# A change to a kernel

A Trainium2 kernel in Tile. Each change is traced through the code before it is run; then its result is given, and at the end why.

## The inputs

From the reference program:

~~~python
D_MODEL = 2048
BATCH = 1
SEQ = 256
DEPTH = 1
N_MEM = 256
NORM_EPS = 1e-6
SSD_WIDTH = D_MODEL // 2
SSD_HEAD_DIM = 64
SSD_HEADS = SSD_WIDTH // SSD_HEAD_DIM
SSD_GROUPS = 2
SSD_HEADS_PER_GROUP = SSD_HEADS // SSD_GROUPS
SSD_STATE = 128
SSD_CONV = 4
SSD_CHUNK = 128
SSD_CONV_DIM = SSD_WIDTH + 2 * SSD_GROUPS * SSD_STATE
SSD_IN = SSD_WIDTH + SSD_CONV_DIM + SSD_HEADS
RWKV_WIDTH = D_MODEL - SSD_WIDTH
RWKV_HEAD_DIM = 64
RWKV_HEADS = RWKV_WIDTH // RWKV_HEAD_DIM
RWKV_DECAY_RANK = 96
RWKV_AAA_RANK = 96
RWKV_GATE_RANK = 256
RWKV_IN = 3 * RWKV_WIDTH + RWKV_DECAY_RANK + RWKV_AAA_RANK + RWKV_GATE_RANK
RWKV_LN_EPS = 64e-5
MIX_WIDTH = SSD_WIDTH + RWKV_WIDTH
D_IN = SSD_IN + RWKV_IN
XATTN_HEADS = 4
XATTN_HEAD_DIM = D_MODEL // XATTN_HEADS
D_FF = 4 * D_MODEL
N_Q_HEADS = 16
N_KV_HEADS = 2
HEAD_DIM = 64
Q_PER_KV = N_Q_HEADS // N_KV_HEADS
WINDOW = 128
BLOCK = 128
ATTN_WIDTH = N_Q_HEADS * HEAD_DIM
KV_WIDTH = N_KV_HEADS * HEAD_DIM
SSM_GROUP = 16
def setup_inputs(seed=0):
    out = dict(first_inputs(seed))
    for name, value in second_inputs(seed + 1).items():
        if name != "x":
            out[name + "_2"] = value
    return out
def setup_inputs(seed=0):
    import zlib
    import numpy as np
    out = dict(_drawn_inputs(seed))
    spreads = {}
    factors = {'ssd_conv_b': 5.883,
     'ssd_norm_g': 4.377,
     'rwkv_w2': 6.392,
     'rwkv_a0': 3.647,
     'rwkv_k_k': 4.021,
     'rwkv_k_a': 2.707,
     'rwkv_ln_w': 7.649,
     'rwkv_ln_b': 8.0,
     'norm_x_g': 8.0,
     'norm_mem_g': 8.0,
     'norm_ffn_g': 2.973,
     'attn_norm_g_2': 6.805,
     'b_in_2': 4.392,
     'attn_sinks_2': 17.051,
     'ssm_a_re_2': 64.0,
     'ssm_a_im_2': 30.192,
     'ssm_log_dt_2': 37.48,
     'ssm_b_re_2': 41.376,
     'ssm_b_im_2': 46.216,
     'ssm_c_re_2': 42.456,
     'ssm_c_im_2': 42.584,
     'b_glu_2': 8.0,
     'ffn_norm_g_2': 3.642,
     'conv_b_2': 5.382,
     'final_norm_g_2': 7.755}
    for name, (base, spread) in spreads.items():
        noise = np.random.default_rng([zlib.crc32(name.encode()), seed]).standard_normal(out[name].shape)
        drawn = base * np.exp(spread * noise) if base else spread * noise
        out[name] = __import__('jax').numpy.asarray(drawn.astype(out[name].dtype))
    for name, factor in factors.items():
        out[name] = (out[name] * factor).astype(out[name].dtype)
    return out
~~~

## The kernel

This version passes the check below. Parts that the changes do not touch are left out, as marked.

~~~python
import math
from contextlib import ExitStack
import numpy as np
import concourse.bass as bass
import concourse.tile as tile
from concourse import mybir
from concourse._compat import with_exitstack
F32 = mybir.dt.float32
F32R = mybir.dt.float32r
I32 = mybir.dt.int32
AF = mybir.ActivationFunctionType
ALU = mybir.AluOpType
AX = mybir.AxisListType
P = 128
S = 256
D = 2048
EPS = 1e-6
K0 = math.exp(-0.5)
RAW, AHEAD = 3, 4
NG, NM, NX = 42, 35, 6
NT, T2, NTM, KB = 6, 6, 8, 3
NMM, NMB, NMC = 4, 5, 7
WIDE = {"w_in": 8, "wk": 8, "w1": 16, "w2a": 4, "w2b": 4, "w2c": 2, "w_out2": 4, "w_up": 22, "w_da": 4, "w_db": 4}
LIVE, OL, LAT, XS = 4, 4, 0.28, 1.0
VM, VT, XM = 2, 1, 8
_rw = [(n, i) for i in range(8) for n in "krv"]
_sd = [("bc", i) for i in range(4)] + [("xs", i) for i in range(8)] + [("z", i) for i in range(8)]
IN_TILES = [("pw", 0), ("pa", 0), ("pg", 0), ("pg", 1)]
for _r, _s in zip(range(0, 24, 4), (None, 0, 4, 8, 12, 16)):
    IN_TILES += _rw[_r:_r + 4] + ([] if _s is None else _sd[_s:_s + 4])
def _blocks(widths, k):
    out, off = [], 0
    nk = k // P
    for w in widths:
        units, kc = [], 1024 // w
        for c in range(0, nk, kc):
            n = min(kc, nk - c)
            units.append((c, n, off))
            off += P * n * w
        out.append((w, units))
    return out, off
def _flat(w, widths):
    k = w.shape[0]
    nk = k // P
    parts, col = [], 0
    for width in widths:
        blk, kc = w[:, col:col + width].reshape(nk, P, width), 1024 // width
        for c in range(0, nk, kc):
            parts.append(np.ascontiguousarray(blk[c:c + kc].transpose(1, 0, 2)).reshape(-1))
        col += width
    return np.concatenate(parts)
CUT_D = [512] * 3 + [256, 128, 128]
CUT_IN = [512] + [256] * 20 + [512]
CUT_K = [256] * 8
CUT_O = [256] * 8
SEQ = [("w_in", range(len(CUT_IN))), ("wk", range(len(CUT_K))), ("wv", range(4)), ("w_outa", range(len(CUT_O))), ("w_outb", range(len(CUT_O))), ("wq", range(4)), ("wo", range(4)),
       ("w1", range(6)), ("w2a", range(4)), ("w1", range(6, 11)), ("w2b", range(4)),
       ("w1", range(11, 16)), ("w2c", range(len(CUT_D))), ("w_in2", range(12)), ("w_ba", range(4)),
       ("w_glu", range(2)), ("w_bs", range(4)), ("w_out2", range(4)), ("w_up", range(11)), ("w_da", range(4)),
       ("w_up", range(11, 22)), ("w_db", range(len(CUT_D)))]
WIDTHS = {
    "w_in": CUT_IN,
    "wk": CUT_K, "wv": [512] * 4, "w_outa": CUT_O, "w_outb": CUT_O, "wq": [512] * 4, "wo": [512] * 4,
    "w1": [512] * 16, "w2a": [512] * 4, "w2b": [512] * 4, "w2c": CUT_D,
    "w_in2": [512] * 11 + [256],
    "w_glu": [512] * 2, "w_ba": [512] * 4, "w_bs": [512] * 4, "w_out2": [512] * 4,
    "w_up": [512] * 22, "w_da": [512] * 4, "w_db": CUT_D,
}
KDIM = {
    "w_in": D, "wk": D, "wv": D, "w_outa": 1024, "w_outb": 1024, "wq": D, "wo": D, "w1": D, "w2a": 3072, "w2b": 2560, "w2c": 2560,
    "w_in2": D, "w_glu": 512, "w_ba": 1024, "w_bs": 512, "w_out2": D, "w_up": D, "w_da": 2816, "w_db": 2816,
}
VECS = [
    ("norm_mix_g", 16), ("norm_mem_g", 16), ("norm_x_g", 16), ("norm_ffn_g", 16), ("final_norm_g", 16),
    ("attn_norm_g_2", 16), ("ffn_norm_g_2", 16), ("final_norm_g_2", 16),
    ("mu_pw", 1), ("mu_pa", 1), ("mu_pg", 2), ("mu_r", 8), ("mu_k", 8), ("mu_v", 8),
    ("w0", 8), ("a0", 8), ("k_k", 8), ("k_a", 8), ("r_k", 8), ("ln_w", 8), ("ln_b", 8),
    ("conv_w", 48), ("conv_b", 12), ("ssd_d", 8), ("ssd_norm_g", 8),
    ("b_q", 8), ("b_k", 1), ("b_v", 1), ("b_u", 4), ("b_ga", 16), ("b_gs", 16),
    ("a_re", 16), ("a_im", 16), ("log_dt", 16), ("ssm_d", 4), ("b_glu", 8),
    ("conv2_w", 132), ("conv2_b", 44),
    ("dt_bias", 16), ("a_log", 16), ("sinks", 16),
]
VOFF, _o = {}, 0
for _n, _c in VECS:
    VOFF[_n] = _o
    _o += _c
NVEC = _o
def _cols(v):
    v = np.asarray(v).reshape(-1)
    n = -(-v.size // P) * P
    if n != v.size:
        v = np.concatenate([v, np.zeros(n - v.size, v.dtype)])
    return v.reshape(-1, P).T
def _consts():
    i = np.arange(P)
    cc = {}
    cc["ident"] = np.eye(P)
    le = (i[:, None] <= i[None, :]).astype(np.float32)
    lt = (i[:, None] < i[None, :]).astype(np.float32)
    cc["mk"] = np.concatenate([le, lt], 1)
    bo = np.kron(np.eye(2), np.ones((64, 64)))
    cc["bones"] = bo
    cc["bone2"] = np.kron(np.eye(2), np.ones((64, 1)))
    s = np.arange(2 * P)
    dist = i[:, None] + P - s[None, :]
    cc["dist"] = np.where((dist >= 0) & (dist < P), dist, 1e33)
    slopes = (2.0 ** (-8.0 * np.arange(1, 17, dtype=np.float32) / 16)).astype(np.float32)
    cc["nslope"] = np.tile(-slopes[None, :], (P, 1))
    return {k: np.ascontiguousarray(v, dtype=np.float32) for k, v in cc.items()}
CONSTS = _consts()
COFF, _o = {}, 0
for _n, _v in CONSTS.items():
    COFF[_n] = _o
    _o += _v.shape[1]
NCONST = _o
def host(inputs):
    a = {k: np.asarray(v) for k, v in inputs.items()}
    sq = {k: (v[0] if v.ndim > 1 and v.shape[0] == 1 else v) for k, v in a.items()}
    out = {}
    def tok(x):
        return np.ascontiguousarray(x.T.reshape(16, P, S).transpose(1, 0, 2)).reshape(P, 16 * S)
    out["x"] = tok(sq["x"])
    out["mem"] = tok(sq["mem"])
    w = sq["w_in"]
    z = lambda n: np.zeros((D, n), w.dtype)
    rb = 2576
    tile_of = lambda o, i: w[:, o + i * P:o + (i + 1) * P]
    src = {"pg": rb + 3264, "r": rb, "k": rb + 1024, "v": rb + 2048, "bc": 2048, "xs": 1024, "z": 0}
    cols = [np.concatenate([w[:, rb + 3072:rb + 3168], w[:, 2560:2576], z(16)], 1),
            np.concatenate([w[:, rb + 3168:rb + 3264], z(32)], 1)]
    cols += [tile_of(src[n], i) for n, i in IN_TILES[2:]]
    out["w_in"] = _flat(np.concatenate(cols, 1), WIDTHS["w_in"])
    for n, src in (("wk", "xattn_wk"), ("wv", "xattn_wv"), ("wq", "xattn_wq"), ("wo", "xattn_wo"), ("w1", "ffn_w1"),
                   ("w_out2", "w_out_2"), ("w_bs", "w_branch_ssm_2")):
        out[n] = _flat(sq[src], WIDTHS[n])
    out["w_outa"] = _flat(sq["w_out"][:1024], WIDTHS["w_outa"])
    out["w_outb"] = _flat(sq["w_out"][1024:], WIDTHS["w_outb"])
    out["w2a"] = _flat(sq["ffn_w2"][:3072], WIDTHS["w2a"])
    out["w2b"] = _flat(sq["ffn_w2"][3072:5632], WIDTHS["w2b"])
    out["w2c"] = _flat(sq["ffn_w2"][5632:], WIDTHS["w2c"])
    hperm = np.concatenate([np.concatenate([np.arange(h * 64, h * 64 + 64), np.arange((h + 8) * 64, (h + 8) * 64 + 64)])
                            for h in range(8)])
    w = sq["w_in_2"]
    b = sq["b_in_2"]
    out["w_in2"] = _flat(np.concatenate([w[:, 1024:1792], w[:, hperm], w[:, 1792:]], 1), WIDTHS["w_in2"])
    g = sq["w_glu_2"]
    bg = sq["b_glu_2"]
    gl, bgl = [], []
    for i in range(4):
        for o in (0, 512):
            gl.append(g[:, o + i * P:o + (i + 1) * P])
            bgl.append(bg[o + i * P:o + (i + 1) * P])
    out["w_glu"] = _flat(np.concatenate(gl, 1), WIDTHS["w_glu"])
    out["w_ba"] = _flat(sq["w_branch_attn_2"][hperm], WIDTHS["w_ba"])
    w = sq["w_up_2"]
    cols = []
    for i in range(22):
        cols += [w[:, 5632 + 256 * i:5632 + 256 * (i + 1)], w[:, 256 * i:256 * (i + 1)]]
    out["w_up"] = _flat(np.concatenate(cols, 1), WIDTHS["w_up"])
    out["w_da"] = _flat(sq["w_down_2"][:2816], WIDTHS["w_da"])
    out["w_db"] = _flat(sq["w_down_2"][2816:], WIDTHS["w_db"])
    mu = sq["rwkv_mu"]
    rep = lambda v: np.tile(np.asarray(v).reshape(1, -1), (P, 1))
    cw = sq["ssd_conv_w"].reshape(4, 1536)
    cb = sq["ssd_conv_b"]
    xperm = np.concatenate([np.arange(1024, 1536), np.arange(0, 1024)])
    vec = {n: _cols(sq[n]) for n in ("norm_mix_g", "norm_mem_g", "norm_x_g", "norm_ffn_g", "final_norm_g", "attn_norm_g_2",
                                     "ffn_norm_g_2", "final_norm_g_2", "ssd_norm_g")}
    vec.update(
        mu_pw=_cols(mu[3072:3168]), mu_pa=_cols(mu[3168:3264]), mu_pg=_cols(mu[3264:3520]),
        mu_r=_cols(mu[:1024]), mu_k=_cols(mu[1024:2048]), mu_v=_cols(mu[2048:3072]),
        conv_w=np.concatenate([_cols(cw[j][xperm]) for j in range(4)], 1), conv_b=_cols(cb[xperm]),
        ssd_d=_cols(np.repeat(sq["ssd_d"], 64)),
        b_q=_cols(b[:1024][hperm]), b_k=_cols(b[1024:1152]), b_v=_cols(b[1152:1280]), b_u=_cols(b[1280:1792]),
        b_ga=_cols(b[1792:3840]), b_gs=_cols(b[3840:5888]),
        a_re=_cols(sq["ssm_a_re_2"]), a_im=_cols(sq["ssm_a_im_2"]), log_dt=_cols(np.repeat(sq["ssm_log_dt_2"], 64)),
        ssm_d=_cols(sq["ssm_d_2"]), b_glu=_cols(np.concatenate(bgl)),
        conv2_w=np.concatenate([_cols(sq["conv_w_2"][j]) for j in range(3)], 1), conv2_b=_cols(sq["conv_b_2"]),
        dt_bias=rep(sq["ssd_dt_bias"]), a_log=rep(sq["ssd_a_log"]), sinks=rep(sq["attn_sinks_2"]),
    )
    for n in ("w0", "a0", "k_k", "k_a", "r_k", "ln_w", "ln_b"):
        vec[n] = _cols(sq["rwkv_" + n])
    out["vec"] = np.ascontiguousarray(np.concatenate([vec[n] for n, _ in VECS], 1))
    out["cst"] = np.concatenate(list(CONSTS.values()), 1)
    lora = np.stack([np.pad(sq["rwkv_w2"], ((0, 32), (0, 0))), np.pad(sq["rwkv_a2"], ((0, 32), (0, 0))),
                     sq["rwkv_g2"][:P], sq["rwkv_g2"][P:]], 1)
    out["lora"] = np.ascontiguousarray(lora.reshape(P, 4, 8, P).transpose(2, 0, 1, 3)).reshape(8, P, 4 * P)
    lane = np.arange(P)[:, None, None] % 32 // 8
    c, i = np.arange(8)[None, :, None], np.arange(32)[None, None, :]
    out["eye32"] = np.ascontiguousarray((i == 4 * c + lane).astype(np.float32)).reshape(P, 256)
    bl = np.zeros((2, P, 4, P), np.float32)
    cl = np.zeros((2, P, 16, 32), np.float32)
    for r, (bn, cn) in enumerate((("ssm_b_re_2", "ssm_c_re_2"), ("ssm_b_im_2", "ssm_c_im_2"))):
        bb, cc = sq[bn], sq[cn]
        for gg in range(32):
            i, e = gg // 2, gg % 2
            bl[r, 32 * (i % 4) + 16 * e:32 * (i % 4) + 16 * e + 16, i // 4, 64 * e:64 * e + 64] = bb[gg].T
            cl[r, 64 * e:64 * e + 64, i, 16 * e:16 * e + 16] = cc[gg].T
    out["s5b"] = np.ascontiguousarray(bl.transpose(1, 0, 2, 3)).reshape(P, -1)
    out["s5c"] = np.ascontiguousarray(cl.transpose(1, 0, 2, 3)).reshape(P, -1)
    return out
class Meter:
    FIXED = {"pe": 0.03, "dve": 0.07, "act": 0.09, "pool": 0.27}
    RATE = {"pe": 0.00167, "dve": 0.00105, "act": 0.00085, "pool": 0.00193}
    def __init__(self):
        self.clk = dict.fromkeys(self.FIXED, 0.0)
        self.t = 0.0
    def now(self):
        return self.clk["pe"]
    def charge(self, kind, n, dtype=F32):
        cost = self.FIXED[kind] + self.RATE[kind] * n if dtype == F32 else 0.000419 * n
        start = max(self.clk[kind], self.now())
        self.clk[kind] = start + cost
        self.t = max(self.t, start) + cost + LAT
class Metered:
    def __init__(self, meter, kind, eng):
        self.meter, self.kind, self.eng = meter, kind, eng
    def __getattr__(self, name):
        f = getattr(self.eng, name)
        if name == "dma_start":
            return f
        def call(o, *a, **k):
            self.meter.charge(self.kind, math.prod(o.shape[1:]), a[0].dtype if name == "matmul" else F32)
            return f(o, *a, **k)
        return call
class Engines:
    def __init__(self, nc, meter):
        self.sync = nc.sync
        self.vector, self.scalar = Metered(meter, "dve", nc.vector), Metered(meter, "act", nc.scalar)
        self.gpsimd, self.tensor = Metered(meter, "pool", nc.gpsimd), Metered(meter, "pe", nc.tensor)
class Late:
    def __init__(self, items, start):
        self.items, self.start = items, start
    def __getitem__(self, k):
        return self.items[self.start + k]
class Rows(dict):
    def __init__(self, net):
        super().__init__()
        self.net = net
    def __missing__(self, name):
        while name not in self:
            assert self.net.sides
            self.net.step(True)
        return self[name]
class Net:
    def __init__(self, ctx, tc, io):
        self.meter = Meter()
        self.tc, self.nc, self.io, self.ctx = tc, Engines(tc.nc, self.meter), io, ctx
        pool = lambda name, bufs, **k: ctx.enter_context(tc.tile_pool(name=name, bufs=bufs, **k))
# ... lines 251 to 257 left out
        self.mp = self.mctx.enter_context(tc.tile_pool(name="m", bufs=NM, side="right"))
        self.tp = pool("tmp", NT)
        self.sp = pool("small", 8)
        self.banks(NMM, "a")
        self.ready, self.raws, self.nraw, self.nunit = [], {}, 0, 0
        self.units, self.dmas = [], []
# ... lines 264 to 272 left out
    def banks(self, n, phase):
        if phase != "a":
            self.bankctx.close()
        self.bankctx = self.ctx.enter_context(ExitStack())
        pool = lambda name, bufs: self.bankctx.enter_context(self.tc.tile_pool(name=name + phase, bufs=bufs, space=bass.MemoryType.PSUM))
        if n < 7:
            self.ps, self.ps2, self.mmp = pool("ps", 6 - n), pool("pd", 1), pool("mm", n)
        else:
            self.ps, self.mmp = pool("ps", 8 - n), pool("mm", n)
    def g(self, name, dt=F32, shape=(P, S)):
        return self.gp.tile(list(shape), dt, tag="g", name=name)
    def m(self, name):
        return self.mp.tile([P, S], F32, tag="g", name=name)
    def tm(self, name):
        return self.tp.tile([P, S], F32, tag="tm", name=name, bufs=NTM)
    def t(self, name, dt=F32, shape=(P, S)):
        return self.tp.tile(list(shape), dt, tag="t", name=name)
    def t2(self, name):
        return self.t2p.tile([P, 512], F32, tag="t2", name=name)
    def pair(self, pl, name, dt=F32):
        return pl.tile([P, 2, S], dt, tag="p", name=name)
    def small(self, name, n, kind="s"):
        return self.sp.tile([P, n], F32, tag=f"{kind}{n}", name=name)
    def pst(self, name):
        return self.ps.tile([P, 512], F32, tag="ps", name=name)
    def pst2(self, name):
        t = self.ps2.tile([P, 2, 512], F32, tag="pd", name=name)
        return [t[:, 0], t[:, 1]]
    def tt(self, o, a, b, op, e=None):
        return (e or self.nc.vector).tensor_tensor(o, a, b, op=op)
    def mul(self, o, a, b, e=None):
        return self.tt(o, a, b, ALU.mult, e)
    def add(self, o, a, b, e=None):
        return self.tt(o, a, b, ALU.add, e)
    def sub(self, o, a, b, e=None):
        return self.tt(o, a, b, ALU.subtract, e)
    def stt(self, o, a, s, b, op0, op1):
        return self.nc.vector.scalar_tensor_tensor(o, a, s, b, op0=op0, op1=op1)
    def ts(self, o, a, s1, s2, op0, op1=ALU.bypass, e=None):
        return (e or self.nc.vector).tensor_scalar(o, a, s1, s2, op0=op0, op1=op1)
    def act(self, o, a, f, **k):
        return self.nc.scalar.activation(o, a, f, **k)
    def split(self, src, name, scale=None, pools=None):
        if pools is None or isinstance(pools, tuple):
            hi, lo = ((pl or self.gp).tile([P, S], F32R, tag="g", name=name + e) for e, pl in zip("hl", pools or (None, None)))
            out = hi, lo
        else:
            out = self.pair(pools, name, F32R)
            hi, lo = out[:, 0], out[:, 1]
        if scale is None:
            self.act(hi, src, AF.Copy)
            self.sub(lo, src, hi.bitcast(F32))
        else:
            self.act(hi, src, AF.Copy, scale=scale)
            self.stt(lo, src, scale, hi.bitcast(F32), ALU.mult, ALU.subtract)
        return out
    def beside(self, mms):
        for n, (o, a, b, first, last) in enumerate(mms):
            ins = self.nc.tensor.matmul(o, a, b, start=first, stop=last)
            if n:
                self.tc.keep_in_program_order(ins)
    def side(self, gen, hop=0.0):
        self.sides.append([self.meter.t, gen, hop])
    def step(self, force=False):
        mt, keep = self.meter, self.meter.t
        if force and self.sides:
            mt.clk["pe"] = min([e[0] for e in self.sides if e[0] > mt.now()], default=mt.now())
        for e in list(self.sides):
            if e[0] <= mt.now():
                mt.t = max(e[0], mt.now())
                try:
                    next(e[1])
                    e[0] = mt.t + e[2]
                except StopIteration:
                    self.sides.remove(e)
        mt.t = keep
    def limited(self, kind, n, gen):
        while self.busy.get(kind, 0) >= n:
            yield
        self.busy[kind] = self.busy.get(kind, 0) + 1
        yield from gen
        self.busy[kind] -= 1
    def drain(self):
        while self.sides:
            self.step(True)
    def fetch(self, upto, between=None):
        while self.nraw < min(upto, len(self.units)):
            dn, db, dw, dc, dm, off = self.units[self.nraw]
            raw = self.rawp.tile([P, 1024], F32, tag="raw", name=f"raw_{dn}_{db}_{dc}")
            src = self.io[dn][off:off + P * dm * dw].rearrange("(p f) -> p f", p=P)
            for a, b in self.pieces(self.nraw, dm, dw):
                self.nc.sync.dma_start(raw[:, a:b], src[:, a:b])
                if between:
                    between.pop()()
            self.raws[self.nraw] = raw
            self.nraw += 1
    def pieces(self, unit, m, width):
        return [(k * width, (k + 1) * width) for k in range(m)] if unit == 0 else [(0, m * width)]
    def prep(self, between=None):
        if self.nunit == len(self.units):
            return
        name, b, width, c0, m, _ = self.units[self.nunit]
        self.fetch(self.nunit + RAW)
        self.meter.t = self.meter.now()
        raw = self.raws.pop(self.nunit)[:, :m * width]
        wh = self.whp.tile([P, 1024], F32R, tag="wh", name=f"wh_{name}_{b}_{c0}")[:, :m * width]
        wl = self.wlp.tile([P, 1024], F32R, tag="wl", name=f"wl_{name}_{b}_{c0}")[:, :m * width]
        for a, e in self.pieces(self.nunit, m, width):
            self.nc.scalar.copy(wh[:, a:e], raw[:, a:e])
            self.sub(wl[:, a:e], raw[:, a:e], wh[:, a:e].bitcast(F32))
            if between:
                between.pop()()
        self.nunit += 1
        v = lambda x: x.rearrange("p (k n) -> p k n", k=m)
        self.ready.append((name, b, c0, m, v(wh), v(wl), self.meter.t))
    def gemm(self, name, acts, evac, blocks=None, moving_w=False, hook=None):
        nc, mt = self.nc, self.meter
        widths = WIDTHS[name]
        nk = KDIM[name] // P
        cnt = 0
        for blk in (range(len(widths)) if blocks is None else blocks):
            width = widths[blk]
            wide = blk < WIDE.get(name, 0)
            base = sum(widths[:blk]) // P
            nt = 2 if moving_w else width // P
            pss = [self.mmp.tile([P, 512], F32, tag="mm", name=f"mm_{name}_{blk}_{i}") for i in range(nt)]
            for c in range(0, nk, 1024 // width):
                rn, rb, c0, m, wh, wl, t = self.ready.pop(0)
                mt.clk["pe"] = max(mt.now(), t)
                assert (rn, rb, c0) == (name, blk, c)
                for n in range(nt):
                    s = slice(n * P, (n + 1) * P)
                    for k in range(m):
                        while acts[c + k] is None:
                            self.step(True)
                        pair = not isinstance(acts[c + k], tuple)
                        hi, lo = (acts[c + k][:, 0], acts[c + k][:, 1]) if pair else acts[c + k]
                        first, last = c + k == 0, c + k == nk - 1
                        if moving_w:
                            o = pss[n]
                            ops = ((o, hi[:, s], wl[:, k]), (o, lo[:, s], wh[:, k]), (o, hi[:, s], wh[:, k]))
                        else:
                            o = pss[n][:, :S]
                            if pair and wide:
                                both = acts[c + k].rearrange("p a n -> p (a n)")
                                ops = ((pss[n], wh[:, k, s], both), (o, wl[:, k, s], hi))
                                if last:
                                    ops = ops[::-1]
                            else:
                                ops = ((o, wh[:, k, s], hi), (o, wh[:, k, s], lo), (o, wl[:, k, s], hi))
                        for q, (o, a, b) in enumerate(ops):
                            nc.tensor.matmul(o, a, b, start=first and q == 0, stop=last and q == len(ops) - 1)
                    mt.t = mt.now()
                    if c0 + m == nk:
                        if moving_w:
                            evac(blk, n, pss[n])
                        else:
                            o = pss[n][:, :S]
                            if wide:
                                f = self.tm(f"fold{name}{base + n}")
                                self.act(f, pss[n][:, S:], AF.Copy)
                                self.add(f, f, o)
                                o = f
                            evac(base + n, o)
                    self.step()
                if hook:
                    hook(cnt)
                self.prep()
                cnt += 1
    def rsqrt_small(self, v, n, name, kind="s", e=None):
        nc = self.nc
        t = self.small(name + "t", n, kind)
        y = self.small(name + "y", n, kind)
        nc.vector.tensor_single_scalar(t.bitcast(I32), v.bitcast(I32), 1, op=ALU.arith_shift_right)
        self.ts(y.bitcast(I32), t.bitcast(I32), -1.0, float(0x5F3759DF), ALU.mult, ALU.add)
        self.ts(v, v, -0.5, None, ALU.mult, e=e)
        for _ in range(3):
            self.mul(t, y, y, e)
            self.mul(t, t, v, e)
            if e is None:
                self.stt(y, t, 1.5, y, ALU.add, ALU.mult)
            else:
                self.ts(t, t, 1.5, None, ALU.add, e=e)
                self.mul(y, y, t, e)
        return y
    def col_sums(self, acc, name, pt=None):
        pt = self.pst(name) if pt is None else pt
        accs = acc if isinstance(acc, list) else [acc]
        for c in range(2):
            for k, a in enumerate(accs):
                self.nc.tensor.matmul(pt[:, c:c + 1], a[:, c * P:(c + 1) * P], self.ones, start=k == 0, stop=k == len(accs) - 1)
        return pt
    def bcast(self, col, name, pt=None):
        pt = self.pst(name) if pt is None else pt
        for c in range(2):
            self.nc.tensor.matmul(pt[:, c * P:(c + 1) * P], col[:, c:c + 1].broadcast_to((P, P)), self.ident,
                                  start=True, stop=True)
        return pt[:, :S]
    def rms_col(self, acc, n, eps, name, pt=None, e=None):
        kind = "s" if pt is None else "n"
        pt = self.col_sums(acc, name + "ss") if pt is None else self.col_sums(acc, name, pt)
        v = self.small(name + "v", 2, kind)
        self.ts(v, pt[:, 0:2], 1.0 / n, eps, ALU.mult, ALU.add)
        return self.rsqrt_small(v, 2, name, kind, e)
    def norm_rows(self, acc, n, eps, name, wait=1):
        for _ in range(wait):
            yield
        pt = self.pst(name + "ss") if name == "in" else self.mmp.tile([P, 512], F32, tag="mm", name=name + "ss")
        self.C[name] = self.rms_col(acc, n, eps, name, pt)
        if wait:
            yield
        self.R[name] = self.row(self.C[name], "row_" + name, pt[:, S:])
        yield
    def row(self, col, name, pt=None):
        r = self.rowp.tile([P, S], F32, tag="row", name=name)
        self.act(r, self.bcast(col, name + "b", pt), AF.Copy)
        return r
    def v(self, name, i=0, n=1):
        o = VOFF[name] + i
        return self.vec[:, o:o + n]
    def c(self, name, a=0, b=None):
        o = COFF[name]
        return self.cst[:, o + a:o + (CONSTS[name].shape[1] if b is None else b)]
    def shift_mix(self, ut, mu, i, out, rows=P):
        self.act(out, ut[:rows, 4:260], AF.Copy, scale=self.half["1-" + mu][:rows, i:i + 1])
        self.stt(out, ut[:rows, 3:259], self.v(mu, i)[:rows], out, ALU.mult, ALU.add)
    def utile(self, ps, rB, name):
        ut = self.up.tile([P, 260], F32, tag="u", name=name)
        self.nc.gpsimd.memset(ut[:, 0:4], 0.0)
        self.mul(ut[:, 4:260], ps, rB)
        return ut
    def rwkv_prep(self, i, ur, uk, uv, qd):
        nc = self.nc
        st = qd[i] = {}
        r, k, v = (self.m(f"{n}{i}") for n in "rkv")
        self.shift_mix(uk, "mu_k", i, k)
        self.shift_mix(ur, "mu_r", i, r)
        self.shift_mix(uv, "mu_v", i, v)
        yield
        while i > self.outs + LIVE:
            yield
        lo = self.g(f"lora{i}")
        nc.sync.dma_start(lo, self.io["lora"][i][:, 0:S])
        lws = self.split(lo, f"lora{i}")
        yield
        pt = self.pst(f"wa{i}")
        for a, x in enumerate((self.th, self.pa)):
            self.hilo(pt[:, a * S:(a + 1) * S], [w[:96, a * P:(a + 1) * P] for w in lws], x)
        sg, ic = self.t(f"sg{i}"), self.t(f"ic{i}")
        self.act(sg, pt[:, :S], AF.Tanh, scale=0.5, bias=self.half["w0"][:, i:i + 1])
        self.act(ic, pt[:, S:], AF.Tanh, scale=0.5, bias=self.half["a0"][:, i:i + 1])
        cs = self.csp.tile([P, 2, 129], F32, tag="cs", name=f"cs{i}")
        e1 = self.csp.tile([P, 2, 129], F32, tag="cs", name=f"e1{i}")
        nc.gpsimd.memset(cs[:, :, 0:1], 0.0)
        for c in range(2):
            nc.vector.tensor_tensor_scan(cs[:, c, 1:], self.onesf, sg[:, c * P:(c + 1) * P], 0.0, op0=ALU.add, op1=ALU.add)
        yield
        bm = self.small(f"bm{i}", 4)
        self.ts(bm[:, 0:2], cs[:, :, 64], K0 / 2, None, ALU.mult)
        self.ts(bm[:, 2:4], cs[:, :, 64], -K0 / 2, None, ALU.mult)
        sc = self.scp.tile([P, 1], F32, tag="sc", name=f"sc{i}")
        self.sub(sc, cs[:, 0, 64:65], cs[:, 0, 128:129])
        self.sub(sc, sc, cs[:, 1, 64:65])
        e2 = self.t(f"e2{i}")
        for c in range(2):
            self.act(e1[:, c], cs[:, c], AF.Exp, scale=-K0 / 2, bias=bm[:, c:c + 1])
            self.act(e2[:, c * P:(c + 1) * P], cs[:, c, 1:], AF.Exp, scale=K0 / 2, bias=bm[:, 2 + c:3 + c])
        self.act(sc, sc, AF.Exp, scale=K0 / 2)
        kq = self.t(f"kq{i}")
        self.act(kq, k, AF.Square, scale=self.v("k_k", i))
        ka, be, al, rh = (self.g(f"{n}{i}") for n in ("ka", "be", "al", "rh"))
        w = lambda a: a.rearrange("p (c t) -> p c t", c=2)
        self.stt(w(al), w(k), self.v("k_k", i), e1[:, :, :P], ALU.mult, ALU.mult)
        self.stt(be, ic, 1.0, e2, ALU.add, ALU.mult)
        self.stt(be, k, self.v("k_k", i), be, ALU.mult, ALU.mult)
        k2 = self.t(f"k2{i}")
        self.ts(k2, ic, -1.0, self.half["k_a"][:, i:i + 1], ALU.add, ALU.mult)
        self.stt(k2, k2, 1.0, k, ALU.add, ALU.mult)
        yield
        pt = self.pst(f"ss{i}")
        for c in range(2):
            nc.tensor.matmul(pt[:, 2 * c:2 * c + 2], kq[:, c * P:(c + 1) * P], self.c("bone2"), start=True, stop=True)
        nn = self.nnp.tile([P, 4], F32, tag="nn", name=f"nn{i}")
        self.ts(nn, pt[:, 0:4], 1e-24, -2.0, ALU.max, ALU.mult)
        nc.vector.reciprocal(nn, nn)
        self.mul(ka, k2, e2)
        self.mul(w(rh), w(r), e1[:, :, 1:])
        q = self.t(f"q{i}")
        self.stt(q, r, self.v("r_k", i), k2, ALU.mult, ALU.mult)
        qh, ql = self.halves(self.t(f"qh{i}", F32R), self.t(f"ql{i}", F32R), q)
        yield
        pb = self.pst(f"pb{i}")
        nc.tensor.matmul(pb[:, :S], self.bones, qh, start=True, stop=False)
        nc.tensor.matmul(pb[:, :S], self.bones, ql, start=False, stop=True)
        bon = self.g(f"bon{i}")
        self.mul(bon, pb[:, :S], v)
        vt = self.g(f"vt{i}")
        for c in range(2):
            nc.tensor.transpose(pb[:, S + c * P:S + (c + 1) * P], v[:, c * P:(c + 1) * P], self.ident)
        self.act(vt, pb[:, S:], AF.Copy)
        yield
        ga = [self.g(f"ga{i}{h}") for h in range(2)]
        pts = self.pst2(f"gb{i}")
        rows = [slice(64 * h, 64 * h + 64) for h in range(2)]
        ch = [slice(c * P, (c + 1) * P) for c in range(2)]
        self.beside([(pts[h][:, cc], be[rows[h], cc], al[rows[h], cc], True, True) for cc in ch for h in range(2)])
        for h in range(2):
            for c, cc in enumerate(ch):
                self.stt(ga[h][:, cc], pts[h][:, cc], nn[:, 2 * c + h:2 * c + h + 1], self.c("mk", P), ALU.mult, ALU.mult)
        st.update(ka=ka, be=be, al=al, rh=rh, vt=vt, ga=ga, bon=bon, sc=sc, nn=nn)
        yield
    def rwkv_inv(self, qn, qd):
        nc = self.nc
        gp = nc.gpsimd
        iv = lambda n: self.ivp.tile([P, 1024], F32, tag="iv", name=f"{n}{qn}")
        Dt = iv("D")
        d4 = Dt.rearrange("p (c g h) -> p c g h", g=4, h=8)
        for i in (2 * qn, 2 * qn + 1):
            for h in range(2):
                for q in range(4):
                    s = slice(32 * q, 32 * q + 32)
                    o = (i % 2) * 4 + 2 * h
                    src = qd[i]["ga"][h].rearrange("p (c t) -> p t c", c=2)[s, 32 * q:32 * q + 32]
                    gp.tensor_copy(d4[s, :, 0, o:o + 2], src)
        gp.tensor_copy(d4[:, :, 1:], d4[:, :, 0:1].broadcast_to((P, 32, 3, 8)))
        for _ in range(3):
            yield
        L = iv("L")
        nc.vector.transpose(L, Dt)
        small = lambda n: self.ivp.tile([P, 256], F32, tag="ivt" + n, name=f"{n}{qn}", bufs=1)
        T, W = small("T"), small("W")
        nc.sync.dma_start(W, self.io["eye32"])
        w3 = W.rearrange("p (c i) -> p c i", i=32)
        for k in range(31, 0, -1):
            c0 = k // 4
            n = 8 - c0
            t3 = T[:, :n * k].rearrange("p (c i) -> p c i", i=k)
            self.mul(t3, L[:, 32 * k:32 * k + k].unsqueeze(1).broadcast_to((P, n, k)),
                     w3[:, c0:, k:k + 1].broadcast_to((P, n, k)), gp)
            self.add(w3[:, c0:, :k], w3[:, c0:, :k], t3, gp)
        for _ in range(4):
            yield
        Q, M = iv("Q"), iv("M")
        j3 = lambda a, n: a.rearrange("p (j c) -> p j c", c=n)
        m3 = j3(M, P)
        Md, MdT, Wc, Y1, Z64 = Q[:, :256], Q[:, 256:512], Q[:, 512:768], T, Q[:, 512:]
        d, z64 = j3(Md, 32), j3(Z64, 64)
        self.tc.keep_in_program_order(nc.vector.transpose(Wc, W))
        nc.vector.tensor_copy(d, Wc.rearrange("p (t o) -> p o t", o=8))
        nc.vector.transpose(MdT, Md)
        gp.memset(M, 0.0)
        gp.memset(Q[:64, 512:], 0.0)
        yield
        blk = [slice(32 * q, 32 * q + 32) for q in range(4)]
        lo, hi = slice(0, 64), slice(64, P)
        gs = [qd[i]["ga"][h][:, c * P:(c + 1) * P] for i in (2 * qn, 2 * qn + 1) for h in range(2) for c in range(2)]
        c32 = [slice(32 * j, 32 * j + 32) for j in range(8)]
        c64 = [slice(64 * j, 64 * j + 64) for j in range(8)]
        pts = self.pst2(f"ia{qn}")
        self.beside([(pts[q // 2][blk[q + 1], c32[j]], gs[j][blk[q], blk[q + 1]], MdT[blk[q], c32[j]], True, True)
                     for j in range(8) for q in (0, 2)])
        self.act(Y1[blk[1]], pts[0][blk[1], :256], AF.Copy)
        nc.vector.tensor_copy(Y1[blk[3]], pts[1][blk[3], :256])
        for q in range(4):
            self.act(m3[blk[q], :, blk[q]], d[blk[q]], AF.Copy)
        for q in range(2):
            gp.tensor_copy(z64[blk[q], :, blk[q]], j3(MdT, 32)[blk[q]])
        yield
        pts = self.pst2(f"ib{qn}")
        self.beside([(pts[q // 2][blk[q], c32[j]], Y1[blk[q + 1], c32[j]], Md[blk[q + 1], c32[j]], True, True)
                     for j in range(8) for q in (0, 2)])
        self.beside([(pts[0][blk[1], c32[j]], Md[blk[1], c32[j]], Y1[blk[1], c32[j]], True, True) for j in range(8)])
        self.act(z64[blk[1], :, blk[0]], j3(pts[0][blk[1], :256], 32), AF.Copy)
        nc.vector.tensor_copy(m3[blk[0], :, blk[1]], j3(pts[0][blk[0], :256], 32))
        nc.vector.tensor_copy(m3[blk[2], :, blk[3]], j3(pts[1][blk[2], :256], 32))
        yield
        pt = self.pst(f"ic{qn}")
        self.beside([(pt[hi, c64[j]], gs[j][lo, hi], Z64[lo, c64[j]], True, True) for j in range(8)])
        self.act(Z64[hi], pt[hi], AF.Copy)
        yield
        pt = self.pst(f"id{qn}")
        self.beside([(pt[lo, c64[j]], Z64[hi, c64[j]], m3[hi, j, hi], True, True) for j in range(8)])
        nc.vector.tensor_copy(m3[lo, :, hi], j3(pt[lo], 64))
        qd["inv"] = m3
    def rwkv_out(self, i, qd):
        nc = self.nc
        st = qd[i]
        ka, be, al, rh, vt, nn, inv = (st["ka"], st["be"], st["al"], st["rh"], st["vt"], st["nn"], qd["inv"])
        hq = (i % 2) * 4
        yt = ka
        h64 = lambda h: slice(64 * h, 64 * h + 64)
        pt = self.pst(f"kt{i}")
        nc.tensor.transpose(pt[:, :P], ka[:, :P], self.ident)
        nc.tensor.transpose(pt[:, P:S], be[:, :P], self.ident)
        kbt = self.gp.tile([P, S], F32, tag="kb", name=f"kbt{i}", bufs=KB)
        self.act(kbt[:, :P], pt[:, :P], AF.Copy)
        self.mul(kbt[:, P:].rearrange("p (h j) -> p h j", h=2), pt[:, P:S].rearrange("p (h j) -> p h j", h=2),
                 nn[:, 0:2].unsqueeze(2).broadcast_to((P, 2, 64)))
        s0 = None
        for c in range(2):
            cc = slice(c * P, (c + 1) * P)
            gks = []
            pts = self.pst2(f"gkp{i}{c}")
# ... lines 676 to 731 left out
        pt = self.pst(f"yT{i}")
# ... lines 733 to 744 left out
    def ssd_conv(self, j, ps, rB):
        ut = self.utile(ps, rB, f"uc{j}")
        w = lambda tap: self.half["conv_w"][:, tap * 12 + j:tap * 12 + j + 1]
        y = self.tm(f"cv{j}")
        self.act(y, ut[:, 4:260], AF.Identity, scale=w(3), bias=self.half["conv_b"][:, j:j + 1])
        for tap in (2, 1, 0):
            self.stt(y, ut[:, 1 + tap:257 + tap], w(tap), y, ALU.mult, ALU.add)
        o = self.m(f"xbc{j}")
        self.silu2(o, y)
        return o
    def silu2(self, o, y):
        self.act(o, y, AF.Tanh)
        self.stt(o, o, 1.0, y, ALU.add, ALU.mult)
    def ssd(self, u0):
        nc = self.nc
        s1 = self.ssdp
        sm = lambda n, k=32: s1.tile([P, k], F32, tag=n, name="ssd_" + n)
        pt = self.pst("dtT")
# ... lines 763 to 784 left out
        pt = self.pst("cs")
# ... lines 786 to 792 left out
        pt = self.pst("csT")
        for c in range(2):
            nc.tensor.transpose(pt[:16, c * P:(c + 1) * P], pcs[:, 16 * c:16 * c + 16], self.ident)
        csh, csl, one = (s1.tile([P, k], F32R, tag=n, name="ssd_" + n) for n, k in (("csh", S), ("csl", S), ("one", 16)))
# ... lines 797 to 804 left out
        pt = self.pst("cb")
# ... lines 806 to 809 left out
        cb = s1.tile([P, 4, P], F32, tag="cb", name="cbm")
        self.mul(cb, pt.rearrange("p (a b) -> p a b", a=4), tri.unsqueeze(1).broadcast_to((P, 4, P)))
        yield
        pt = self.pst("bt")
# ... lines 814 to 889 left out
    def sq_acc(self, acc, src, first, scale=None, e=None):
        kw = {} if scale is None else {"scale": scale}
        sq = acc if first else self.tm("sq")
        self.act(sq, src, AF.Square, **kw)
        if not first:
            self.add(acc, acc, sq, e)
    def hilo(self, o, a, b, first=True, last=True):
        (ah, al), (bh, bl) = a, b
        for q, (x, y) in enumerate(((ah, bh), (ah, bl), (al, bh))):
            self.nc.tensor.matmul(o, x, y, start=first and q == 0, stop=last and q == 2)
    def halves(self, hi, lo, src):
        self.act(hi, src, AF.Copy)
        self.sub(lo, src, hi.bitcast(F32))
        return hi, lo
    def xattn(self, h):
# ... lines 905 to 908 left out
        pt = self.pst(f"sc{h}")
# ... lines 910 to 923 left out
        pt = self.pst(f"pT{h}")
# ... lines 925 to 927 left out
        ph, pl = self.halves(*(self.t2p.tile([P, 2, S], F32R, tag="t2", name=f"pT{h}{e}") for e in "hl"),
                             pt.rearrange("p (a m) -> p a m", a=2))
        vs = [[self.halves(*(self.tp.tile([P, S], F32R, tag="tm", name=f"vs{h}{mt}{a}{e}", bufs=NTM) for e in "hl"), self.vtok[h][mt][a])
# ... lines 931 to 989 left out
        pt = self.pst(f"wo{i}")
# ... lines 991 to 995 left out
    def cell(self, name, dt=F32):
        if self.ncell % 16 == 0:
            self.cells = self.g(f"cells{self.ncell // 16}")
        o = 16 * (self.ncell % 16)
        self.ncell += 1
        c = self.cells[:, o:o + 16]
        return c if dt == F32 else c.bitcast(dt)
    def exp_exact(self, x):
        T = self.cell
# ... lines 1005 to 1024 left out
    def s5_setup(self):
        nc = self.nc
        T = self.cell
        are, aim, ldt = self.v("a_re", 0, 16), self.v("a_im", 0, 16), self.v("log_dt", 0, 16)
# ... lines 1029 to 1088 left out
        self.s5mag = self.s5p.tile([P, 16], F32, tag="mag", name="mag")
# ... lines 1090 to 1093 left out
        self.czr = self.s5p.tile([P, 16, 32], F32, tag="czr", name="czr")
        self.czi = self.s5p.tile([P, 16, 32], F32, tag="czi", name="czi")
# ... lines 1096 to 1109 left out
        for b in range(2):
            c = self.s5p.tile([P, 16, 16], F32, tag=f"ct{b}", name=f"ct{b}")
            s = self.s5p.tile([P, 16, 16], F32, tag=f"st{b}", name=f"st{b}")
# ... lines 1113 to 1140 left out
        tmp = lambda n: self.tm(f"{n}{i}")
# ... lines 1142 to 1204 left out
def tile_net(ctx, tc, io, out):
    m = Net(ctx, tc, io)
    nc = m.nc
    pool = lambda name, bufs: ctx.enter_context(tc.tile_pool(name=name, bufs=bufs))
    m.rowp = pool("row", 2)
    m.t2p = pool("t2", T2)
    m.vec = m.cp.tile([P, NVEC], F32, tag="vec", name="vec")
    m.cst = m.cp.tile([P, NCONST], F32, tag="cst", name="cst")
    m.ident = m.c("ident")
    m.ones = m.cp.tile([P, 1], F32, tag="ones", name="ones")
    m.onesf = m.cp.tile([P, P], F32, tag="onesf", name="onesf")
    nc.gpsimd.memset(m.ones, 1.0)
    nc.gpsimd.memset(m.onesf, 1.0)
    R, C = m.R, m.C
    mixctx = ExitStack()
    mpool = lambda name, bufs: mixctx.enter_context(tc.tile_pool(name=name, bufs=bufs))
# ... lines 1221 to 1227 left out
        def __init__(self, src, gain, name, early):
            self.src, self.gain, self.name, self.early = src, gain, name, early
            self.acts, self.acc, self.raw = [None] * 16, m.m("acc" + name), {}
        def load(self, k):
            if k < 16:
                self.raw[k] = xt = (m.m if self.early else m.tm)(f"{self.name}{k}")
                nc.sync.dma_start(xt, io[self.src][:, k * S:(k + 1) * S])
        def split(self, k):
            if k < 16:
                xt = self.raw.pop(k)
                self.acts[k] = m.split(xt, f"{self.name}s{k}", scale=self.gain[:, k:k + 1], pools=m.ap)
                if self.early:
                    self.raw[k] = xt
                else:
                    self.square(k, xt)
        def square(self, k, xt):
            m.sq_acc(self.acc, xt, k == 0)
            if k == 15:
                m.side(m.norm_rows(self.acc, D, EPS, self.name, 0))
    gmix = m.cp.tile([P, 16], F32, tag="gmix", name="gmix")
# ... lines 1248 to 1251 left out
    warm = m.cp.tile([P, 1], F32, tag="warm", name="warm")
# ... lines 1253 to 1271 left out
    def halves():
        for n, w in (("w0", 8), ("a0", 8), ("k_a", 8), ("conv_w", 48), ("conv_b", 12)):
            m.half[n] = t = m.cp.tile([P, w], F32, tag="half_" + n, name="half_" + n)
            m.ts(t, m.v(n, 0, w), 0.5, None, ALU.mult, e=nc.gpsimd)
        for n, w in (("mu_pw", 1), ("mu_pa", 1), ("mu_pg", 2), ("mu_r", 8), ("mu_k", 8), ("mu_v", 8)):
            m.half["1-" + n] = t = m.cp.tile([P, w], F32, tag="1-" + n, name="om_" + n)
            m.ts(t, m.v(n, 0, w), -1.0, 1.0, ALU.mult, ALU.add, e=nc.gpsimd)
    def hook_in(cnt):
        nonlocal ms
        if cnt == 2:
            nc.sync.dma_start(m.cst, io["cst"])
            m.bones = m.cp.tile([P, P], F32R, tag="bones", name="bonesr")
# ... lines 1284 to 1306 left out
    def quarter(q, qd):
        while len([1 for i in (2 * q, 2 * q + 1) if "bon" in qd.get(i, {})]) < 2:
            yield
        while m.outs < 2 * (q - 1):
            yield
        yield from m.limited("inv", 1, m.rwkv_inv(q, qd))
        for i in (2 * q, 2 * q + 1):
            m.side(m.limited("out", OL, m.rwkv_out(i, qd)))
    def evac_in(n, ps):
        rB = R["in"]
        kind, i = IN_TILES[n]
        if kind == "pw":
# ... lines 1319 to 1322 left out
            m.th = m.halves(*(m.mp.tile([P, S], F32R, tag="g", name="th" + e)[:96] for e in "hl"), d[:96])
            m.side(m.ssd(u0), XS)
        elif kind == "pa":
# ... lines 1326 to 1328 left out
            m.pa = m.halves(*(m.mp.tile([P, S], F32R, tag="g", name="pa" + e)[:96] for e in "hl"), d[:96])
# ... lines 1330 to 1355 left out
    def evac_k(n, ps):
        m.kT[n] = m.m(f"kT{n}")
        m.mul(m.kT[n], ps, R["mem"])
    m.gemm("wk", ms.acts, evac_k)
    m.vtok = [[None, None] for _ in range(4)]
    def evac_v(blk, mt, ps):
        tl = []
        for a in range(2):
            o = (m.m if blk < VM else m.tm if blk == VT else m.g)(f"v{blk}{mt}{a}")
            m.ts(o, ps[:, a * S:(a + 1) * S], C["mem"][:, mt:mt + 1], None, ALU.mult)
            tl.append(o)
        m.vtok[blk][mt] = tl
    mix, xin, freed = [None] * 16, [None] * 16, 0
    def hook_wv(cnt):
        nonlocal freed
        if cnt >= 24:
            freed = cnt - 23
    def mix_split():
        for k in range(16):
            while m.mix[k] is None or freed < 1 + k // 2:
                yield
            mix[k] = m.split(m.mix[k], f"mix{k}", pools=m.ap)
            if k % 2:
                yield
# ... lines 1380 to 1383 left out
    def hook_oa(cnt):
        for n in range(2 * cnt, min(2 * cnt + 2, 16)):
            xin[n] = (m.m if n < XM else m.g)(f"xin{n}")
            ins = nc.sync.dma_start(xin[n], io["x"][:, n * S:(n + 1) * S])
            late(ins)
    def evac_oa(n, ps):
        m.add(xin[n], xin[n], ps)
    m.gemm("w_outa", mix, evac_oa, hook=hook_oa)
    x = None
    def open_x():
        nonlocal x
        m.drain()
        mixctx.close()
        x = pool("x", 1).tile([P, 16, S], F32, tag="x", name="xres")
    def after(n, gvec, accs, name, nxt):
        nxt[n] = m.split(x[:, n], f"{name}{n}", scale=gvec, pools={"xu": m.ap, "xa": (None, m.mp if n < 8 else None)}.get(name, m.mp))
        for acc, sc in accs:
            m.sq_acc(acc, x[:, n], n == 0, sc)
    xa, acc1 = [None] * 16, m.g("acc1")
    def evac_o1(n, ps):
        if n == 0:
            open_x()
        m.add(x[:, n], xin[n], ps)
        xin[n] = None
        after(n, m.v("norm_x_g", n), [(acc1, None)], "xa", xa)
    m.gemm("w_outb", Late(mix, 8), evac_o1)
    mix = m.mix = None
    m.banks(NMB, "b")
    m.meter.FIXED, m.meter.RATE = dict(m.meter.FIXED, pool=0.1), dict(m.meter.RATE, pool=0.0018)
    m.side(m.norm_rows(acc1, D, EPS, "x"))
    m.qT, m.oT = [None] * 16, [None] * 16
    def evac_q(n, ps):
        t = m.t(f"qT{n}")
        m.mul(t, ps, R["x"])
        m.qT[n] = m.split(t, f"qs{n}")
        if n % 4 == 3:
            m.side(m.xattn(n // 4))
# ... lines 1421 to 1423 left out
    def evac_wo(n, ps):
        if n == 0:
            m.qT = m.kT = m.vtok = None
            m.mctx.close()
            m.mp = ctx.enter_context(tc.tile_pool(name="mb", bufs=16, side="right"))
        m.add(x[:, n], x[:, n], ps)
        after(n, m.v("norm_ffn_g", n), [(acc2, None)], "xf", xf)
    m.gemm("wo", m.oT, evac_wo)
    m.oT = None
    def ffn_norm():
        yield from m.norm_rows(acc2, D, EPS, "ffn")
        rr = m.rowp.tile([P, S], F32, tag="row", name="row2sq")
        m.mul(rr, R["ffn"], R["ffn"])
        R["ffn2"] = rr
        yield
        yield from m.s5_setup()
    s5ctx = ExitStack()
    m.s5p = s5ctx.enter_context(tc.tile_pool(name="s5p", bufs=1))
    m.s5b = [m.s5p.tile([P, 2, 4, P], F32R, tag=f"s5b{e}", name=f"s5b{e}") for e in "hl"]
    for a in range(2):
        raw = m.t2(f"s5braw{a}")
# ... lines 1445 to 1449 left out
    fa = m.sp.tile([P, 16], F32, tag="fa", name="fa", bufs=1)
# ... lines 1451 to 1455 left out
        def evac_1(n, ps):
            z, t = m.t(f"z{n}"), m.t(f"zz{n}")
            m.act(z, ps, AF.Relu)
            m.stt(t, ps, 0.0, z, ALU.max, ALU.mult)
            hid[n - 4 * b0] = m.split(t, f"hid{n}", pools=m.ap if n - 4 * b0 < 16 else None)
        def evac_2(n, ps):
            t = m.t(f"f{n}")
            m.mul(t, ps, R["ffn2"])
            m.add(x[:, n], x[:, n], t)
            if end:
                after(n, fa[:, n:n + 1], [(acc3, None), (acc4, m.v("final_norm_g", n))], "xb", xb)
# ... lines 1467 to 1473 left out
        pt = m.pst("r34ss")
# ... lines 1475 to 1485 left out
    bq8 = m.sp.tile([P, 8], F32, tag="bq8", name="bq8", bufs=1)
    late(m.ts(bq8, m.v("b_q", 0, 8), 0.125, None, ALU.mult))
    bgh = m.sp.tile([P, 32], F32, tag="bgh", name="bgh", bufs=1)
    late(m.ts(bgh, m.v("b_ga", 0, 32), 0.5, None, ALU.mult))
    bglh = m.sp.tile([P, 8], F32, tag="bglh", name="bglh", bufs=1)
# ... lines 1491 to 1511 left out
            def vtr():
                yield
                pt = m.pst("v2")
                for c in range(2):
                    nc.tensor.transpose(pt[:, c * P:(c + 1) * P], vb[:, c * P:(c + 1) * P], m.ident)
                m.v2 = m.g("v2t")
                m.act(m.v2, pt[:, :S], AF.Copy)
# ... lines 1519 to 1529 left out
    xb = None
    ss = [None] * 4
    pend = {}
    def evac_glu(n, ps):
        if n % 2 == 0:
            pend[0] = t = m.t(f"gv{n}")
            m.ts(t, ps, m.v("b_glu", n), None, ALU.add)
        else:
            t = m.t(f"gg{n}")
            m.act(t, ps, AF.Tanh, scale=0.5, bias=bglh[:, n:n + 1])
            m.stt(t, t, 1.0, pend[0], ALU.add, ALU.mult)
            ss[n // 2] = m.split(t, f"ss{n}", scale=0.5)
    def evac_ba(n, ps):
        m.stt(sg[n], sg[n], 1.0, ps, ALU.add, ALU.mult)
    mg = [None] * 16
    def evac_bs(n, ps):
        m.stt(sg[16 + n], sg[16 + n], 1.0, ps, ALU.add, ALU.mult)
        m.add(sg[n], sg[n], sg[16 + n])
        mg[n] = m.split(sg[n], f"mg{n}", scale=0.5, pools=m.mp)
# ... lines 1549 to 1553 left out
    m.hx = pool("hx", NX)
    m.banks(NMC, "c")
    m.gemm("w_bs", ss, evac_bs)
    sg = ss = None
    xu, acc5 = [None] * 16, m.g("acc5")
    def evac_o2(n, ps):
        late(m.stt(x[:, n], x[:, n], m.v("final_norm_g", n), R["r3"], ALU.mult, ALU.mult))
        m.add(x[:, n], x[:, n], ps)
        after(n, m.v("ffn_norm_g_2", n), [(acc5, None)], "xu", xu)
# ... lines 1563 to 1587 left out
        def evac_d(n, ps):
            m.add(x[:, n], x[:, n], ps)
            if half:
                if n < 15:
                    m.sq_acc(acc6, x[:, n], n == 0)
                else:
                    m.act(sq6, x[:, n], AF.Square)
                m.act(x[:, n], x[:, n], AF.Copy, scale=m.v("final_norm_g_2", n))
# ... lines 1596 to 1604 left out
def kernel(**inputs):
# ... lines 1606 to 1609 left out
    for name, a in host(inputs).items():
        arrays[f"in_{name}_dram"] = a
        io[name] = nc.dram_tensor(f"in_{name}_dram", a.shape, mybir.dt.from_np(a.dtype), kind="ExternalInput").ap()
    out = nc.dram_tensor("out_0_dram", (P, 16 * S), F32, kind="ExternalOutput").ap()
# ... lines 1614 to 1619 left out
~~~

## The check

Each version is built for the chip and then run in the instruction-level simulator with its race detector on. The run must end, and the outputs must be finite and agree with the reference within bounds. A version can fail by a data race, a semaphore race, a deadlock, NaN or inf, wrong values, a read of memory that it has not written, or a refusal by the build. The simulator fills memory that was never written with NaN and refuses most reads of bytes that still belong to an earlier tile. Tile gives a tile its slot at its first write; tiles of one tag take their slots in the order in which the code first writes them, while other ready work may be reordered; a deadlock over slots is found when the kernel is built. The race detector takes semaphore waits and drains, with what follows from them, as order. Queue order serves between TensorE's matmuls and transposes, except in the row-tile case below; on another engine it does not order a compute instruction's write after an earlier compute instruction's read, whatever the distance. It also counts as data races, when nothing orders them, two engines on one PSUM bank and 32-partition quadrant, reads included; two matmuls from different row tiles of one tiling mode into one bank and quadrant; and two Pool instructions in which different Q7 cores both read or both write the same 16 partitions, the cores being counted from each operand's start partition. A wait on an engine's compute instruction covers its earlier compute instructions. Most reads of SBUF or PSUM bytes last written under another tensor's name are refused, padding included.

## Change 1, to the kernel above

~~~diff
--- before.py
+++ after.py
@@ -19,7 +19,7 @@
 RAW, AHEAD = 3, 4
 NG, NM, NX = 42, 35, 6
 NT, T2, NTM, KB = 6, 6, 8, 3
-NMM, NMB, NMC = 4, 5, 7
+NMM, NMB, NMC = 4, 4, 7
 WIDE = {"w_in": 8, "wk": 8, "w1": 16, "w2a": 4, "w2b": 4, "w2c": 2, "w_out2": 4, "w_up": 22, "w_da": 4, "w_db": 4}
 LIVE, OL, LAT, XS = 4, 4, 0.28, 1.0
 VM, VT, XM = 2, 1, 8
@@ -477,7 +477,7 @@
     def norm_rows(self, acc, n, eps, name, wait=1):
         for _ in range(wait):
             yield
-        pt = self.pst(name + "ss") if name == "in" else self.mmp.tile([P, 512], F32, tag="mm", name=name + "ss")
+        pt = self.pst(name + "ss") if name in ("in", "x", "ffn") else self.mmp.tile([P, 512], F32, tag="mm", name=name + "ss")
         self.C[name] = self.rms_col(acc, n, eps, name, pt)
         if wait:
             yield
~~~

### Trace

1. The diff, hunk by hunk.
 - Hunk 1: `NMM, NMB, NMC = 4, 4, 7`. `NMB` goes from 5 to 4 and reaches only `m.banks(NMB, "b")`, so tags "ps" and "mm" get other slot counts in phase b.
 - Hunk 2: in `norm_rows`, the [P, 512] F32 tile `pt` for names "x" and "ffn" comes from tag "ps" instead of "mm". "in" already did so; other names stay on "mm".

2. PSUM space. `banks` with n = 4 takes the branch `n < 7`: "ps" has 6 - 4 = 2 slots of 512 x 4 = 2048 bytes, one bank each. "pd" has 1 slot of [P, 2, 512], two banks. "mm" has 4. The sum is 2 + 2 + 4 = 8 banks. Before it was 1 + 2 + 5 = 8. Phase a already has 2, 2, 4, and phase c has 1 + 7. The Trainium skill gives 8 banks of 2 KiB per partition, so the space closes exactly.

3. Does the emitted order move? `Meter.charge` uses operand shape and dtype, and both candidates for `pt` are [P, 512] F32 with the same slices. `step` and `side` never look at slot counts. The instruction list is therefore the same as before in order and operands. What differs is slot assignment and the waits for slots, and with them possibly the order in which Tile schedules ready work.

4. Can a gemm block get its accumulators from 4 slots? `nt = 2 if moving_w else width // P`, with width 512 at most, gives 4. In `wq` block 0, chunks run c = 0, 2, ..., 14. All four tiles are first written in chunk 0 and held until chunk 14. At c0 + m == 16 the tile n = 0 is evacuated, then 1, 2, 3. Block 1 tile 0 waits for the evacuation of block 0 tile 0, which depends on nothing in block 1. The fold of wide blocks reads `pss[n]` into a "tm" tile and takes no PSUM. The price is less overlap.

5. Does an evacuation need a fifth "mm" slot? `evac_q` reads `R["x"]`, and `Rows.__missing__` forces `norm_rows`. With `pt` on "mm" and 4 slots, that tile would wait for block 0 tile 0, whose evacuation waits for R["x"]: a cycle. The second hunk puts `pt` on "ps", so the norm's matmuls need only a "ps" slot. The cycle does not exist.

6. Can "ps" itself close a cycle for "x"? `open_x` calls `m.drain()` before the residual adds, and the side is started right after `m.banks(NMB, "b")`. `xattn` sides start only in `evac_q`, from n = 3 on, after R["x"] was read. The norm's tile is the first "ps" tile of phase b. `pt` stays live over one yield, until `row` has copied `pt[:, S:]`, and there are 2 slots.

7. And for "ffn"? `ffn_norm` needs `acc2`, completed by the last `evac_wo`. The `wo` gemm consumes all of `m.oT`, so the heads have produced their outputs by then. `yield from m.norm_rows(...)` finishes before `s5_setup` begins in the same generator. `evac_1` reads no R; `evac_2` reads `R["ffn2"]`, formed from the norm on a "ps" slot. Again no "mm" slot is asked for.

8. Do other phase b users take "mm"? Printed users are `gemm` and `norm_rows`. `xattn` prints `pst(f"sc{h}")` and `pst(f"pT{h}")`, `norm34` prints `pst("r34ss")`, `vtr` prints `pst("v2")`. These had one slot and now have two. Parts of `xattn`, `swa`, `s5_table` and `norm34` are left out. An "mm" tile inside `xattn` while `wo` holds four would be fatal, but no printed line shows one.

9. Contents and bank order of the moved tile. `col_sums` starts and stops in each of columns 0 and 1, with one accumulator, so a cleared bit spoils no partial sum. VectorE reads `pt[:, 0:2]`; `bcast` then writes columns 256 to 511 of the same bank. Its operand is `col`, the output of `rsqrt_small`, which follows that read, so data dependence orders TensorE after VectorE. `row` on ScalarE reads only those written columns. No unwritten byte is read.

10. Phase changes. Names "in" and "mem" run in phase a with unchanged choices. `self.ps` is looked up when the generator runs, after `banks` for "x", so a closed pool is not used. Phase c keeps 1 and 7, and where they go through `norm_rows` its norms keep "mm".

11. Weighing. No fault was found. The riskiest new access is the norm's "ps" tile, obtained while four "mm" tiles are held; it closes on `self.pst(name + "ss") if name in ("in", "x", "ffn")` with `pool("ps", 6 - n)` giving two slots. The remaining doubt is a hidden "mm" user in phase b. The forecast is a pass.

Verdict before the run: it passes the check (chance of passing: 90 in 100).

### Result

The version passed the check. It also gave the right result on a Trainium2 chip.

## Why change 1 passed

A near version deadlocked:

~~~text
DeadlockException: Deadlock detected!
Tile xss_8892 (needed by I-8893, InstMatmult from kernel.py::225) is waiting for a slot of tag 'mm' of pool 'mmb' (bufs=4); all of that tag's slots are held by mm_wq_0_0_8840, mm_wq_0_1_8841, mm_wq_0_2_8842, mm_wq_0_3_8843.
Tile vs100h_9777 (needed by I-9779, InstActivation from kernel.py::225) is waiting for a slot of tag 'tm' of pool 'tmp' (bufs=8); all of that tag's slots are held by vs000h_9397, vs000l_9398, vs001h_9401, vs001l_9402, vs010h_9405, vs010l_9406, vs011h_9409, vs011l_9410.
[cut]
~~~

From that version to this one:

~~~diff
--- before.py
+++ after.py
@@ -478,5 +478,5 @@
         for _ in range(wait):
             yield
-        pt = self.pst(name + "ss") if name == "in" else self.mmp.tile([P, 512], F32, tag="mm", name=name + "ss")
+        pt = self.pst(name + "ss") if name in ("in", "x", "ffn") else self.mmp.tile([P, 512], F32, tag="mm", name=name + "ss")
         self.C[name] = self.rms_col(acc, n, eps, name, pt)
         if wait:
~~~

The weak point is the first block of `wq` in phase b. With `NMB` at 4, `gemm` takes four "mm" tiles for block 0 (512 // 128 = 4), and each is freed only by its evacuation. `evac_q` multiplies by `R["x"]`, so no tile is freed until the norm exists. If the norm's own tile needs an "mm" slot, it waits for those evacuations and they wait for it.

The near version differs only in `if name == "in"`, which sent "x" to `self.mmp.tile`. Its message names this: `xss_8892`, needed by the matmul I-8893, waits for tag 'mm' of pool 'mmb' (bufs=4), all held by `mm_wq_0_0_8840` to `mm_wq_0_3_8843`. The entry for `vs100h_9777` on tag 'tm' has larger ids and is likely a consequence, since the attention heads need the same evacuations.

In this version `if name in ("in", "x", "ffn")` takes the tile from "ps", which has 6 - 4 = 2 slots that `wq` never holds. The earlier passing kernel kept the norm on "mm" but had five slots, one more than a block takes. That the slots of one tag are held until released comes from the slot rule and the message. For "ffn" the same cycle through `R["ffn2"]` would need the norm's tile to be first written while `w2a` holds its four "mm" tiles. `SEQ` puts six `w1` blocks before `w2a`, and `evac_1` reads no R, so a norm emitted among them would get an "mm" slot. The line that starts `ffn_norm` is left out, and neither run shows that the "ffn" part of the hunk is needed.

The trace in hindsight. The forecast was right, by the right cause. Step 5 decided it: it described the cycle of the norm tile with `R["x"]` over four "mm" slots, and the near version's message shows exactly that. Recounted: phase b has 2 + 2 + 4 = 8 banks, four tiles per `wq` block, chunks c = 0 to 14. 

Step 8 rested on left-out lines of `xattn`, `swa`, `s5_table` and `norm34`; the pass settles its doubt about a hidden "mm" user that would deadlock. Step 10's "its norms keep "mm"" for phase c also rests on calls that are not printed. Step 7 depends on when `ffn_norm` is started, likewise unprinted; the pass shows no deadlock there.

To carry over. When a pool's slot count is cut to the number of tiles that one gemm block holds, check whether any evacuation of that block needs a value whose own computation takes a slot of the same tag. If it does, that computation can draw from another tag with a slot that can become free, or be first written before the block takes its slots.
